# A change to a kernel

A Trainium2 kernel in Tile. Each change is traced through the code before it is run; then its result is given, and at the end why.

## The inputs

From the reference program:

~~~python
D_MODEL = 1024
BATCH = 1
SEQ = 1024
DEPTH = 1
CTX_LEN = 256
GRID_W = 64
D_MIX = 1024
HEAD_DIM = 64
N_Q_HEADS = 8
N_KV_HEADS = 2
Q_PER_KV = N_Q_HEADS // N_KV_HEADS
D_ATTN = N_Q_HEADS * HEAD_DIM
D_KV = N_KV_HEADS * HEAD_DIM
N_GM_GROUPS = 8
GM_GROUP_DIM = 64
D_GM = N_GM_GROUPS * GM_GROUP_DIM
CHUNK = 128
Q_BLOCK = 128
D_IN = D_ATTN + 2 * D_KV + 2 * D_GM
ROPE_THETA = 10000.0
N_EXPERTS = 16
CAPACITY_FACTOR = 2
EXPERT_FF = 2048
EPS = 1e-6
kernel_name = "hybrid_gqa_gmlp_ecmoe_dit_layer"
_drawn_inputs = setup_inputs
def setup_inputs(seed: int = 0) -> dict:
    key = jax.random.key(seed)
    ks = jax.random.split(key, 21)
    f32 = jnp.float32
    L = DEPTH
    def nrm(k, shape, s):
        return jax.random.normal(k, shape, f32) * s
    return {
        "x": nrm(ks[0], (BATCH, SEQ, D_MODEL), 1.0),
        "c": nrm(ks[1], (BATCH, D_MODEL), 1.0),
        "ctx": nrm(ks[2], (BATCH, CTX_LEN, D_MODEL), 1.0),
        "c_ctx": nrm(ks[3], (D_MODEL,), 1.0),
        "w_mod": nrm(ks[4], (L, D_MODEL, 6 * D_MODEL), D_MODEL ** -0.5),
        "b_mod": nrm(ks[5], (L, 6 * D_MODEL), 0.02),
        "g_mix": 1.0 + nrm(ks[6], (L, D_MODEL), 0.02),
        "g_ffn": 1.0 + nrm(ks[7], (L, D_MODEL), 0.02),
        "w_in": nrm(ks[8], (L, D_MODEL, D_IN), D_MODEL ** -0.5),
        "q_gain": 1.0 + nrm(ks[9], (L, HEAD_DIM), 0.02),
        "k_gain": 1.0 + nrm(ks[10], (L, HEAD_DIM), 0.02),
        "v_gain": 1.0 + nrm(ks[11], (L, D_GM), 0.02),
        "w_s": nrm(ks[12], (L, N_GM_GROUPS, CHUNK, CHUNK), CHUNK ** -0.5),
        "b_s": 1.0 + nrm(ks[13], (L, N_GM_GROUPS, CHUNK), 0.02),
        "w_out": nrm(ks[14], (L, D_MIX, D_MODEL), D_MIX ** -0.5),
        "w_router": nrm(ks[15], (L, D_MODEL, N_EXPERTS), D_MODEL ** -0.5),
        "w1": nrm(ks[16], (L, N_EXPERTS, D_MODEL, EXPERT_FF), D_MODEL ** -0.5),
        "w3": nrm(ks[17], (L, N_EXPERTS, D_MODEL, EXPERT_FF), D_MODEL ** -0.5),
        "w2": nrm(ks[18], (L, N_EXPERTS, EXPERT_FF, D_MODEL), EXPERT_FF ** -0.5),
        "g_final": 1.0 + nrm(ks[19], (D_MODEL,), 0.02),
    }
def setup_inputs(seed=0):
    import zlib
    import numpy as np
    out = dict(_drawn_inputs(seed))
    spreads = {}
    factors = {'ctx': 4.481,
     'g_mix': 2.947,
     'g_ffn': 2.778,
     'q_gain': 8.0,
     'k_gain': 8.0,
     'v_gain': 4.111,
     'b_s': 3.405,
     'g_final': 2.832}
    for name, (base, spread) in spreads.items():
        noise = np.random.default_rng([zlib.crc32(name.encode()), seed]).standard_normal(out[name].shape)
        drawn = base * np.exp(spread * noise) if base else spread * noise
        out[name] = __import__('jax').numpy.asarray(drawn.astype(out[name].dtype))
    for name, factor in factors.items():
        out[name] = (out[name] * factor).astype(out[name].dtype)
    return out
~~~

## The kernel

This version passes the check below. Parts that the changes do not touch are left out, as marked.

~~~python
from contextlib import ExitStack
from itertools import chain, cycle
import concourse.bass as bass
import concourse.tile as tile
from concourse import mybir
from concourse._compat import with_exitstack
F32 = mybir.dt.float32
F32R = mybir.dt.float32r
BF = mybir.dt.bfloat16
I32 = mybir.dt.int32
AF = mybir.ActivationFunctionType
OP = mybir.AluOpType
AX = mybir.AxisListType
PSUM = bass.MemoryType.PSUM
P = 128
D = 1024
# ... lines 17 to 20 left out
NK = NT + NC
DJ = D // P
HD = 64
NQ = 8
NKV = 2
QPK = NQ // NKV
# ... lines 27 to 37 left out
def layer(ctx: ExitStack, tc: tile.TileContext, a, out, dbg=None):
    nc = tc.nc
    dbg = dbg or {}
    def pool(name, bufs=1, side=None, **kw):
        return tc.alloc_tile_pool(name=name, bufs=bufs, side=side, reuse_waits="tile", **kw)
    acc = tc.dram_tile([S, D], F32, name="acc")
    xn2d = tc.dram_tile([S, D], F32, name="xn2d")
    consts = pool("consts")
    rawp = pool("rawp", 2, side="right")
    whl = pool("whl", 6, side="right")
    def w_pair():
        return [[whl.tile([P, 2, 512], F32R, name=n) for n in ("whi", "wlo")] for _ in range(2)]
    def w_part(pair, jj):
        return [w[:, jj % 2, :] for w in pair[jj // 2]]
    ident = consts.tile([P, P], F32, name="ident")
    nc.gpsimd.memset(ident, 1.0)
    nc.gpsimd.affine_select(out=ident, in_=ident, compare_op=OP.is_equal, fill=0.0, base=0,
                            pattern=[[-1, P]], channel_multiplier=1)
    sel4 = consts.tile([4, 2], F32, name="sel4")
    nc.vector.tensor_add(sel4, ident[:4, 0:2], ident[:4, 2:4])
# ... lines 58 to 67 left out
    csil = consts.tile([P, DJ, 2], F32, name="csil")
    c4 = consts.tile([P, DJ, 4], F32R, name="c4")
    modc = consts.tile([P, 16, 2], F32, name="modc")
    modl = consts.tile([P, 32], F32, name="modl")
    B1, B2 = modc[:, 0:8, :], modl[:, 8:16]
    G1 = consts.tile([P, DJ, 2], F32, name="G1")
    G2 = consts.tile([P, DJ], F32, name="G2")
    wr = consts.tile([P, DJ, NE], F32, name="wr")
# ... lines 76 to 82 left out
    HA = [mixp.tile([P, 2, DJ, P], F32R, name=f"H{i}") for i in range(2)]
    gms = pool("gms")
    def gm_tiles(dt):
        return [gms.tile([P, 2048], dt, name=f"gm{i}") for i in range(2)]
    kvp = pool("kvp")
    K1 = kvp.tile([P, NKV, NK * P], F32R, name="K1")
    V = kvp.tile([P, NK * NKV, HD], F32, name="V")
# ... lines 90 to 92 left out
    HL = [kvp.tile([P, 4, DJ, P], F32R, name="HL0")]
    def h1_tiles(dt):
        return [kvp.tile([P, 4, DJ, P], dt, name=n) for n in ("HL1", "HH1")]
    def h_part(w, t):
        return (HA[t // 2][:, t % 2] if t < 4 else HH1[:, t - 4]) if w == 0 else HL[t // 4][:, t % 4]
    psA = pool("psA", 1, space=PSUM)
    xs = pool("xs", 1, side="right")
    mS = tc.manual_schedule()
    mS.__enter__()
    vecs = xs.tile([NV, P], F32, name="vecs")
# ... lines 103 to 105 left out
    pv = psA.tile([P, 512], F32, name="tp", bufs=3)
    nc.tensor.transpose(pv[:, :16], vecs[:16], ident[:16, :16])
    nc.scalar.activation(csil.rearrange("p j i -> p i j"), pv[:, :16].rearrange("p (i j) -> p i j", i=2), AF.Silu)
    nc.vector.tensor_copy(c4[:, :, 0:2], csil)
    nc.vector.tensor_sub(c4[:, :, 2:4], csil, c4[:, :, 0:2].bitcast(F32))
    def split_to(hi, lo, src, eng=None):
        nc.scalar.copy(hi, src)
        (eng or nc.vector).tensor_tensor(lo, src, hi.bitcast(F32), op=OP.subtract)
    XS = {}
    gm4 = gm_tiles(F32)
    def x_load(kt):
        XS[kt] = gm4[kt // 2 - 2][:, kt % 2 * D:(kt % 2 + 1) * D] if 4 <= kt < 8 else xs.tile(
            [P, D], F32, name="x", bufs=4)
        nc.sync.dma_start(XS[kt], a["x"][kt * P:(kt + 1) * P, :] if kt < NT else
                          a["ctx"][(kt - NT) * P:(kt - NT + 1) * P, :])
    def x_prep(kt):
        x = XS[kt]
        jk = xs.tile([P, D], BF, name="jk")
        r = xs.tile([P, 1], F32, name="r", bufs=3)
        nc.scalar.activation(jk, x, AF.Square, accum_out=r)
        rsqrt_mean(r, r, D, 1)
        yield
        nc.vector.tensor_scalar(x, x, r, None, op0=OP.mult)
        yield
    def x_steps(kts):
        gs = [x_prep(kt) for kt in kts]
        next(gs[0])
        for g, g2 in zip(gs, gs[1:] + [iter(())]):
            next(g2, None)
# ... lines 135 to 183 stand in the diff
        w = w.rearrange("p t j c -> p (t j c)").rearrange("p (n a b) -> p n a b", n=2, a=4)
        wraw += [w[:, 0], w[:, 1]]
    wraw += [rawp.tile([P, 4, 512], F32, name="raw") for _ in range(2)]
    CB = (2, 3, 0, 1)
    def mod_load(n):
        nc.sync.dma_start(wraw[n], rows(a["w_mod"], n % 2 * 512, 512, CB[n // 2] * 512, 512))
    def mod_rows(n):
        jh = n % 2
        if jh == 0:
            XS["pr"] = psA.tile([P, 512], F32, name="pj", bufs=4)
        pr = XS["pr"]
        pair = w_pair()
        if n < 7:
            for h in range(2):
                split_to(*pair[h], wraw[n][:, h * 2:h * 2 + 2, :])
        for jj in range(4):
            j = jh * 4 + jj
            wh, wl = w_part(pair, jj)
            if n == 7:
                split_to(wh, wl, wraw[n][:, jj, :])
            nc.tensor.matmul(pr[:4, :], c4[:, j, :], wh, start=(j == 0), stop=False)
            nc.tensor.matmul(pr[:4, :], c4[:, j, :], wl, start=False, stop=(j == DJ - 1))
    def mod_columns(n, pr):
        mr = xs.tile([P, 512], F32, name="h", bufs=2)[:4]
        nc.vector.tensor_copy(mr, pr[:4, :])
        for b in range(4):
            nc.tensor.matmul(pm1[:, CB[n] * 4 + b, :], mr[:, b * P:(b + 1) * P], sel4, start=True, stop=True)
    for n in range(2):
        mod_load(n)
    for r0, nr, src in ((16, 8, "g_mix"), (24, 8, "g_ffn"), (32, 48, "b_mod"), (80, 8, "b_s"), (88, 8, "g_final")):
# ... lines 214 to 220 stand in the diff
        mod_rows(n)
        if n == 2:
            pv = psA.tile([P, 512], F32, name="tp", bufs=3)
            nc.tensor.transpose(pv[:, :NV], vecs, ident[:NV, :NV])
            nc.vector.tensor_copy(colv, pv[:, :NV])
            gmixc, gffnc, bmodc, bsc, gfc = (colv[:, i:j] for i, j in ((16, 24), (24, 32), (32, 80), (80, 88), (88, 96)))
        if n % 2 == 0 and n:
            mod_columns(n // 2 - 1, pr)
        pr = XS["pr"]
        if n == 3:
            rkv = wraw[2]
# ... lines 232 to 251 stand in the diff
    for jh in range(2):
        nc.sync.dma_start(wraw[jh], rows(a["w_in"], jh * 512, 512, c0, 512))
# ... lines 254 to 260 stand in the diff
    cosT, sinT = (pa.tile([P, NT, 32], F32, name=n) for n in ("cosT", "sinT"))
    qgb = pa.tile([P, 2, 32], F32, name="qgb")
    kgb = pa.tile([P, HD], F32, name="kgb")
    vgb = pa.tile([P, 512], F32, name="vgb")
    wsT = pa.tile([P, 8, P], F32, name="wsT")
    kraw = pa.tile([P, NK, NKV, HD], F32, name="kraw")
    for kt in (8, 9):
# ... lines 268 to 278 stand in the diff
    nc.sync.dma_start(sinT, a["sin_t"])
    nc.sync.dma_start(kgb, bcast(a["k_gain"], HD))
    nc.sync.dma_start(vgb, bcast(a["v_gain"], 512))
    wsr = pq_.tile([P, 8, P], F32, name="kr")
    nc.sync.dma_start(wsr, a["w_s"].rearrange("g i j -> i g j"))
    NS = 3 * NT
    C0 = (768 + 512, 768, 0)
    plan = {}
    def at(s, k, f, *args):
        plan.setdefault((s, k), []).append((f, args))
    wst = [wb, [None, None], [None, None]]
    wrest = rawp.tile([P, 4, 512], F32, name="raw")
    def w_load(n, jh, jj):
        r0 = jh * 512 + jj * P
        nc.sync.dma_start(wrest[:, jj, :], a["w_in"][r0:r0 + P, C0[n]:C0[n] + 512])
    def w_split(n, jh, jj):
        if jj == 0:
            wst[n][jh] = w_pair()
        split_to(*w_part(wst[n][jh], jj), wrest[:, jj, :], nc.vector if jh and jj % 2 == 0 else nc.gpsimd)
    for n in (1, 2):
        s0 = (n - 1) * NT
        for jj in range(4):
# ... lines 301 to 306 left out
    def g_load(n):
        if n < 64:
            cb, j = divmod(n, DJ)
            nc.sync.dma_start(wg[:, n % 4, :], a["w_mod"][j * P:(j + 1) * P, 2048 + cb * 512:2560 + cb * 512])
    def g_unit(n):
        cb, j = divmod(n, DJ)
        if n < 64:
            if j == 0:
                gs[cb] = pq_.tile([P, 512], F32, name="g", bufs=2)
                nc.scalar.activation(gs[cb], wg[:, n % 4, :], AF.Copy, scale=csil[:, 0, 0:1])
# ... lines 317 to 320 left out
        if j == 2 and cb:
            gs["pm"] = psA.tile([P, 512], F32, name="pk", bufs=1)
            for b_ in range(4):
                nc.tensor.matmul(gs["pm"][:, b_:b_ + 1], gs[cb - 1][:, b_ * P:(b_ + 1) * P], onec, start=True, stop=True)
        if j == 4 and cb:
            c = (cb - 1) * 4
            nc.vector.tensor_tensor(modl[:, c:c + 4], gs["pm"][:, :4], bmodc[:, 16 + c:20 + c], op=OP.add)
# ... lines 328 to 338 left out
    def k_norm(step):
        kv = kraw.rearrange("p t g d -> p (t g) d")
        if step == 0:
            ks["big"] = pq_.tile([P, NK, NKV, HD], F32, name="big")
            ks["ss"] = pq_.tile([P, NK * NKV], F32, name="kss")
            nc.scalar.activation(ks["big"], kraw, AF.Square)
        big, ss = ks["big"], ks["ss"]
        if step == 1:
            nc.vector.tensor_reduce(out=ss, in_=big.rearrange("p t g d -> p (t g) d"), axis=AX.X, op=OP.add)
            rsqrt_mean(ss, ss, HD, NK * NKV)
        if step == 2:
            nc.vector.tensor_tensor(kv, kv, ss.unsqueeze(2).to_broadcast([P, NK * NKV, HD]), op=OP.mult)
        if step == 3:
            nc.vector.tensor_tensor(kv, kv, kgb[:, None, :].to_broadcast([P, NK * NKV, HD]), op=OP.mult)
        if step == 4:
            ks["kr"] = pq_.tile([P, NT, NKV * 2, 32], F32, name="kr")
        tk = big.rearrange("p t g d -> p (t g d)")[:, :NT * 128].rearrange("p (t g s i) -> p t g s i", t=NT, g=NKV, s=2)
        xk = kraw[:, :NT].rearrange("p t g (s i) -> p t g s i", s=2)
        sb = sinT.unsqueeze(2).to_broadcast([P, NT, NKV, 32])
        if step == 4:
            nc.vector.tensor_tensor(ks["kr"], kraw[:, :NT].rearrange("p t g (s i) -> p t (g s) i", s=2),
                                    cosT.unsqueeze(2).to_broadcast([P, NT, NKV * 2, 32]), op=OP.mult)
# ... lines 361 to 367 left out
    def k_pair(t2, step):
        if step == 0:
            kd = ks["kd"] = pq_.tile([P, 2, NKV, 2, HD], F32, name="vp")
            for s_ in range(2):
                kt = t2 * 2 + s_
                src = ks["kr"][:, kt].rearrange("p (g s) i -> p g (s i)", g=NKV) if kt < NT else kraw[:, kt]
                nc.vector.tensor_copy(kd[:, s_], src.unsqueeze(2).to_broadcast([P, NKV, 2, HD]))
        if step == 1:
            pk = psA.tile([P, 512], F32, name="tp", bufs=3)
            ks["pk"] = pk.rearrange("p (g t) -> p g t", g=NKV)
            for s_ in range(2):
                for g in range(NKV):
                    nc.tensor.transpose(pk[:, (g * 2 + s_) * P:(g * 2 + s_ + 1) * P],
                                        ks["kd"][:, s_, g].rearrange("p a d -> p (a d)"), ident)
        kc = K1[:, :, t2 * 2 * P:(t2 + 1) * 2 * P]
        if step == 2:
            nc.scalar.copy(kc, ks["pk"])
# ... lines 385 to 391 left out
    def ws_transposed():
        for h in range(2):
            pw = psA.tile([P, 512], F32, name="tp", bufs=3)
            for g in range(4):
                nc.tensor.transpose(pw[:, g * P:(g + 1) * P], wsr[:, h * 4 + g, :], ident)
            nc.scalar.copy(wsT[:, h * 4:h * 4 + 4, :], pw.rearrange("p (g i) -> p g i", g=4))
    at(0, 7, ws_transposed)
    ps = {}
    vst = {}
    def v_norm(t):
        vg = vst[t] = pq_.tile([P, 512], F32, name="vv", bufs=2)
        nc.scalar.activation(vg, ps[t], AF.Gelu)
# ... lines 404 to 412 left out
    def v_mix(t, hf):
        pm = vst["pm", hf] = psA.tile([P, 512], F32, name="tp", bufs=3).rearrange("p (g s d) -> p g s d", g=4, s=2)
# ... lines 415 to 428 left out
    gmt = gm_tiles(F32)
    gmall = [gmt[t // 4][:, t % 4 * 512:(t % 4 + 1) * 512] for t in range(NT)]
    def u_gate(s):
        u = pq_.tile([P, 512], F32, name="vv", bufs=2)
        nc.scalar.activation(u, ps[s], AF.Gelu)
# ... lines 434 to 444 left out
    def q_norm(t):
        if t == 0:
            qst["tmp"] = pq_.tile([P, NK, NKV, HD], F32, name="big").rearrange("p t g d -> p (t g d)")
        sq = qst["tmp"][:, :512]
        nc.scalar.activation(sq, ps[2 * NT + t] if t < LATE else qst[t].rearrange("p h d -> p (h d)"), AF.Square)
# ... lines 450 to 452 left out
    def q_gain(t):
# ... lines 454 to 458 left out
        if 3 <= t:
            for h in range(NQ):
                nc.scalar.activation(qn[:, h], ps[2 * NT + t][:, h * HD:(h + 1) * HD], AF.Copy,
                                     scale=qst["ss", t][:, h:h + 1])
        else:
            nc.vector.tensor_tensor(qn, ps[2 * NT + t].rearrange("p (h d) -> p h d", h=NQ),
# ... lines 465 to 483 left out
    def q_keep(t):
        qst[t] = V[:, (t - LATE) * NQ:(t - LATE + 1) * NQ]
        nc.scalar.copy(qst[t].rearrange("p h d -> p (h d)"), ps[2 * NT + t])
# ... lines 487 to 505 left out
    hflat = [w.rearrange("p t j c -> p (t j c)") for w in (HL[0], HL[1], HH1)]
    K2 = hflat[0][:, :2560].rearrange("p (g k) -> p g k", g=NKV)
    QAB = [[hflat[0][:, 2560:3072], hflat[0][:, 3072:3584]], [hflat[0][:, 3584:], hflat[1][:, 3584:]]]
    VH, VL = (hflat[i][:, :(1 + 2 * NK * NKV) * HD] for i in (1, 2))
    def k_second(g):
        nc.scalar.copy(K2[:HD, g], K1[:HD, g])
# ... lines 512 to 519 left out
    def v_split():
        hi, lo = (w.rearrange("p (b d) -> p b d", d=HD)[:, 1::2, :] for w in (VH, VL))
        split_to(hi, lo, V)
# ... lines 523 to 530 left out
    def head(u, psum, tags):
        ptile = lambda k: psum.tile([P, 512], F32, name=tags[k][0], bufs=tags[k][1])
        t, g = divmod(u, NKV)
        QA, QB = QAB[0][u % 2], QAB[1][u % 2]
        st = {}
        def double():
            h0, n = (0, NQ) if u == 0 else (g * QPK, QPK)
            nc.scalar.copy(QD[:, h0:h0 + n], qall[t][:, h0 * HD:(h0 + n) * HD].rearrange("p (h d) -> p h d", h=n).unsqueeze(
                2).to_broadcast([P, n, 2, HD]))
        def turn(s):
            if s == 0:
                st["pq"] = ptile(0)
            nc.tensor.transpose(st["pq"][:, s * P:(s + 1) * P], QD[:, g * QPK + HORD[s]].rearrange("p a d -> p (a d)"),
                                ident)
        def high():
            (nc.vector.tensor_copy if u else nc.scalar.copy)(QA, st["pq"])
# ... lines 547 to 566 left out
        def spread(h):
            if h == 0:
                st["pm"] = ptile(0)
            nc.tensor.transpose(st["pm"][:, h * P:(h + 1) * P], st["m4"][:, h:h + 1].to_broadcast([P, P]), ident)
        def done():
            (nc.vector.tensor_copy if u else nc.scalar.copy)(QB[HD:], st["pm"][HD:])
            U[u] = (QA, QB)
        return dict(double=double, turn=turn, high=high, low=low, most=most, top=top, spread=spread, done=done)
    def in_order(f):
        f["double"]()
        yield
        for s in range(QPK):
            f["turn"](s)
# ... lines 580 to 592 left out
    h0 = in_order(head(0, psA, (("tp", 3), ("tp", 3))))
    def head0(n):
        for _ in range(n):
            next(h0, None)
# ... lines 597 to 599 left out
    for s in range(NS):
        n, t = divmod(s, NT)
        p = ps[s] = psA.tile([P, 512], F32, name="pj", bufs=4)
        hh, hl = h_part(0, t), h_part(1, t)
        for j in range(DJ):
            hi, lo = w_part(wst[n][j // 4], j % 4)
            nc.tensor.matmul(p, hh[:, j, :], hi, start=(j == 0), stop=False)
            nc.tensor.matmul(p, hh[:, j, :], lo, start=False, stop=False)
            nc.tensor.matmul(p, hl[:, j, :], hi, start=False, stop=(j == DJ - 1))
            for f, args in plan.pop((s, j), ()):
                f(*args)
    for sk in sorted(plan):
        for f, args in plan[sk]:
            f(*args)
    for _ in h0:
        pass
    pa.release()
    pq_.release()
    pb_ = pool("pb", 1)
    q_keep(NT - 1)
    mS.__exit__(None, None, None)
    psA.release()
# ... lines 622 to 627 stand in the diff
    def row_form(psum, dst, cols, hf, bufs=2):
        pb = psum.tile([P, 512], F32, name="tp", bufs=bufs)
        for jj in range(4):
            j = hf * 4 + jj
            nc.tensor.transpose(pb[:, jj * P:(jj + 1) * P], cols[:, j:j + 1].to_broadcast([P, P]), ident)
        nc.scalar.copy(dst[:, hf * 512:(hf + 1) * 512], pb)
    def gates(step):
        if step == 0:
            U["pr"] = psB.tile([P, 512], F32, name="po", bufs=2)
        for j in range(step * 4, step * 4 + 4):
            nc.tensor.matmul(U["pr"][:, :NE], B2[:, j:j + 1].to_broadcast([P, P]), wr[:, j, :], start=(j == 0),
                             stop=(j == DJ - 1))
        if step == 1:
            nc.vector.tensor_copy(brow, U["pr"][:, :NE])
            nc.vector.scalar_tensor_tensor(G2, modl[:, 16:24], 1.0, gffnc, op0=OP.add, op1=OP.mult)
            nc.vector.tensor_tensor(wr, wr, G2.unsqueeze(2).to_broadcast([P, DJ, NE]), op=OP.mult)
    def scores(u, kt):
        QA, QB = U[u]
        g = u % NKV
        pst = psB.tile([P, 512], F32, name="st", bufs=2)
        nc.tensor.matmul(pst, K1[:, g, kt * P:(kt + 1) * P], QA, start=True, stop=False)
        nc.tensor.matmul(pst, K2[:, g, kt * P:(kt + 1) * P], QB, start=False, stop=True)
        pf = pb_.tile([P, 512], F32, name="pf", bufs=4)
        nc.scalar.activation(pf, pst, AF.Exp, scale=HD ** -0.5)
        return pf
    def halves(pf):
        ph = pb_.tile([P, 512], F32R, name="ph", bufs=LAG)
        nc.scalar.copy(ph, pf)
        pl = pb_.tile([P, 512], F32R, name="pl", bufs=LAG)
        nc.gpsimd.tensor_tensor(pl, pf, ph.bitcast(F32), op=OP.subtract)
        return ph, pl
    def values(u, k, ph, pl, o):
        t, g = divmod(u, NKV)
        if k == 0 and o == 0:
            U["po", u] = psB.tile([P, 512], F32, name="po", bufs=2)
        b = (k * NKV + g) * 2 * HD
        blk = slice(b, b + 2 * HD) if o else slice(b + HD, b + 3 * HD)
        sl = slice(o * 256, (o + 1) * 256)
        for n, (st, mv) in enumerate(((VH, ph), (VL, ph), (VH, pl))):
            nc.tensor.matmul(U["po", u][:, sl], st[:, blk], mv[:, sl], start=(k == 0 and o == 0 and n == 0),
                             stop=(k == NK - 1 and n == 2), skip_group_check=True)
    def divide(u):
        t, g = divmod(u, NKV)
        po = U.pop(("po", u))
        del U[u]
        rec = pb_.tile([P, 256], F32, name="rec", bufs=1)
        nc.scalar.copy(rec[:HD], po[HD:, 0:256])
        nc.scalar.copy(rec[HD:], po[:HD, 256:512])
# ... lines 676 to 683 left out
    def w_out(cb, jh, later=None):
        raw = rawp.tile([P, 4, 512], F32, name="raw")
        nc.sync.dma_start(raw, rows(a["w_out"], jh * 512, 512, cb * 512, 512))
        if later is not None:
            later.append(raw)
            return
        pair = wob[cb][jh] = w_pair()
        for jj in range(4):
            hi, lo = w_part(pair, jj)
            nc.scalar.copy(hi, raw[:, jj, :])
            yield
            nc.vector.tensor_sub(lo, raw[:, jj, :], hi.bitcast(F32))
            yield
    wlast = []
    NU = NT * NKV
    LAG = 5
    parts = {}
    side = chain(w_out(0, 0), q_late(NT - 2), w_out(0, 1), q_late(NT - 1), w_out(1, 0), w_out(1, 1, wlast))
    CT, CP = {}, {"ps": psB}
    def c_load(t, step):
        if step == 0:
            CT["x", t] = CP["p"].tile([P, D], F32, name="xr", bufs=3)
            nc.sync.dma_start(CT["x", t], a["x"][t * P:(t + 1) * P, :])
        if step == 1:
            m = (raw5 if t else rawp).tile([P, 2, DJ, P], F32R, name="raw")
            mh, ml = CT["m", t] = m[:, 0], m[:, 1]
            split_to(mh[:, :4, :], ml[:, :4, :], qall[t].rearrange("p (j t) -> p j t", j=4), nc.gpsimd)
        if step == 2:
            CT["g"] = CP["ps"].tile([P, 512], F32, name="tp", bufs=2 if t else 1)
            for jj in range(4):
                nc.tensor.transpose(CT["g"][:, jj * P:(jj + 1) * P], gmall[t][:, jj * P:(jj + 1) * P], ident)
        mh, ml = CT["m", t] if step else (None, None)
        if step == 3:
            nc.scalar.copy(mh[:, 4:, :], CT["g"].rearrange("p (j t) -> p j t", j=4))
        if step == 4:
            nc.vector.tensor_sub(ml[:, 4:, :], CT["g"].rearrange("p (j t) -> p j t", j=4), mh[:, 4:, :].bitcast(F32))
    C_AT = 12
    HEAD = {(0, 0): (("turn", 0), ("turn", 1)), (0, 1): (("turn", 2), ("turn", 3), ("high",), ("low",)),
            (1, 1): (("most", 0),), (2, 0): (("most", 1),), (2, 1): (("most", 2),), (3, 0): (("most", 3),),
# ... lines 723 to 729 stand in the diff
        if (kt, half) == (6, 0) and u + 2 < NU:
            H[u + 2] = head(u + 2, psB, (("tp", 1), ("ap", 3)))
            H[u + 2]["double"]()
        if u and (kt, half) in SIDE:
# ... lines 734 to 739 stand in the diff
    H = {1: head(1, psB, (("tp", 1), ("ap", 3)))}
    for i in range(NU * NK + LAG):
        u, kt = divmod(i, NK)
        if fresh:
            parts[i - 1] = halves(fresh)
        fresh = scores(u, kt) if i < NU * NK else None
        place(u, kt, 0)
        next(fin, None)
        if i >= LAG:
            values(*divmod(i - LAG, NK), *parts[i - LAG], 0)
        place(u, kt, 1)
        if i >= LAG:
            v, k = divmod(i - LAG, NK)
            values(v, k, *parts.pop(i - LAG), 1)
            if k == NK - 1:
                fin = divide(v)
                next(fin)
        if i >= NU * NK - C_AT and (i - NU * NK + C_AT) % 2 == 0 and i < NU * NK - C_AT + 8:
            c_load(0, 1 + (i - NU * NK + C_AT) // 2)
    for _ in fin:
        pass
    for _ in side:
        pass
    for t in range(NT):
        dump(f"o{t}", qall[t])
    mB.__exit__(None, None, None)
# ... lines 766 to 772 stand in the diff
    rt = pool("rt", side="right")
    pe_ = pool("pe", 1, side="right")
    psC = pool("psC", 1, space=PSUM)
# ... lines 776 to 782 stand in the diff
                            pattern=[[1, P]], channel_multiplier=-1)
    ones_bf = pc_.tile([P, P], BF, name="ones_bf")
    nc.vector.memset(ones_bf, 1.0)
    slots = rt.tile([P, CAP], BF, name="slots")
    nc.gpsimd.iota(slots, pattern=[[1, CAP]], base=1, channel_multiplier=0, allow_small_or_imprecise_dtypes=True)
    info = rt.tile([P, NT, NE, 5], BF, name="info")
    pos = rt.tile([P, NT, NE], BF, name="pos")
    for t in range(NT):
        nc.vector.memset(info[:, t, :, 0:1], float(t))
    pio = pc_.tile([P, 1], F32, name="pio")
    nc.gpsimd.iota(pio, pattern=[[0, 1]], base=0, channel_multiplier=1, allow_small_or_imprecise_dtypes=True)
# ... lines 794 to 809 left out
    def sort_chunk(t, src):
# ... lines 811 to 818 left out
        for q in range(4):
            (nc.scalar.copy if q == 3 else nc.vector.tensor_copy)(x[:, q * 32:(q + 1) * 32], l[q * 32:q * 32 + NE, :])
# ... lines 821 to 843 left out
    def c_proj(t, k, j):
        j0, n = c_cuts(t)[k]
        if j == 0:
            CT["ps", k] = psC.tile([P, 512], F32, name="pj", bufs=3)
        ps, (mh, ml) = CT["ps", k][:, :n * P], CT["m", t]
        c0 = j0 % 4 * P
        hi, lo = (w[:, c0:c0 + n * P] for w in w_part(wob[j0 // 4][j // 4], j % 4))
        nc.tensor.matmul(ps, mh[:, j, :], hi, start=(j == 0), stop=False)
        nc.tensor.matmul(ps, mh[:, j, :], lo, start=False, stop=False)
        nc.tensor.matmul(ps, ml[:, j, :], hi, start=False, stop=(j == DJ - 1))
    def c_half(t, k):
# ... lines 855 to 858 left out
        y = CT["ps", k][:, :n * P]
        nc.vector.tensor_tensor(y, y, gt1b[:, j0 * P:(j0 + n) * P], op=OP.mult)
# ... lines 861 to 864 left out
    def c_mean(t, k):
        sq = CT["sq", t]
        if k == 0:
            nc.vector.tensor_scalar(sq[:, 0:1], sq[:, 0:1], 1.0, D * EPS, op0=OP.mult, op1=OP.add)
        else:
# ... lines 870 to 874 left out
            nc.vector.tensor_scalar(sq[:, 1:2], sq[:, k:k + 1], sq[:, 0:1], 1.0 / D, op0=OP.add, op1=OP.mult)
            nc.gpsimd.tensor_tensor(sq[:, 2:3], sq[:, 1:2], mhalf[:, :1], op=OP.pow)
    def c_norm(t):
        xr = CT["x", t]
        nc.sync.dma_start(acc[t * P:(t + 1) * P, :], xr)
        xn = pc_.tile([P, D], F32, name="xn", bufs=2)
        nc.scalar.mul(xn, xr, CT["sq", t][:, 2:3])
        nc.sync.dma_start(xn2d[t * P:(t + 1) * P, :], xn)
    def c_turn(t, k):
        CT["t"] = psC.tile([P, 512], F32, name="tp", bufs=2)
        j0, n = c_cuts(t)[k]
        for jj in range(n):
            nc.tensor.transpose(CT["t"][:, jj * P:(jj + 1) * P], CT["x", t][:, (j0 + jj) * P:(j0 + jj + 1) * P], ident)
    def c_copy(t, k):
        n = c_cuts(t)[k][1]
        CT["xT"] = pc_.tile([P, 4, P], F32, name="xT", bufs=2)
        nc.scalar.copy(CT["xT"][:, :n], CT["t"][:, :n * P].rearrange("p (j t) -> p j t", j=n))
    def c_logits(t, k):
        if k == 0:
            CT["pl", t] = psC.tile([P, 512], F32, name="pr", bufs=3)
        j0, n = c_cuts(t)[k]
        for jj in range(n):
            j = j0 + jj
            nc.tensor.matmul(CT["pl", t][:, :NE], CT["xT"][:, jj, :], wr[:, j, :], start=(j == 0), stop=(j == DJ - 1))
    def c_soft(t, step):
        if step == 0:
# ... lines 901 to 904 left out
            nc.scalar.activation(lg, lg, AF.Exp, bias=st[:, 0:1], accum_out=st[:, 1:2])
# ... lines 906 to 909 left out
        if step == 2:
            dst = pc_.tile([P, 32], F32, name="adl", bufs=2)
            nc.vector.transpose(dst, affs32[:, t:t + 2, :].rearrange("p t e -> p (t e)"))
            if t == NT - 1:
                CT["last"] = sort_chunk(t, dst)
            else:
                CT["run"] = chain(CT["run"], sort_chunk(t, dst))
    def c_sort(n):
        for _ in range(n):
            next(CT["run"], None)
    pools = {"raw1": rawp, "raw2": raw2, "raw4": raw4, "pe": pe_, "raw5": raw5, "gt": gtp, "mix": mixp, "gm": gms}
    r1, r2, r4, r5, r6 = (((f"raw{k}", "raw"),) for k in (1, 2, 4, 5, 6))
    m1, m2, m3, m4 = ((w,) for w in (("mix", "H0"), ("gm", "gm0"), ("mix", "H1"), ("gm", "gm1")))
    ONCE = {3: (("pe", "thl"), ("pe", "ye")), 12: (("gt", "gt2b"), ("pe", "xc")), 16: (("pd", "xa"),)}
# ... lines 924 to 926 left out
    NQT = NE * 4
    BLK, HALF = [], []
    for i in range(NQT + 1):
        if i < NQT:
            e, q = divmod(i, 4)
            for w in ("w1", "w3"):
                for jh in range(2):
                    HALF += [(len(BLK), hf, i, w, jh * 2 + hf) for hf in range(2)]
                    BLK.append(rows(a[w][e], jh * 512, 512, q * 512, 512))
        if i:
            e, q = divmod(i - 1, 4)
            if i == NQT - 1:
                ACC = len(BLK)
                BLK += [rows(acc, k * 256, 256, 0, D) for k in range(NT // 2)]
            for fh in range(2):
                HALF += [(len(BLK), hf, i, "w2", fh * 2 + hf) for hf in range(2)]
                BLK.append(rows(a["w2"][e], q * 512 + fh * 256, 256, 0, D))
    NB = len(BLK)
    raws, after = {}, {}
    PLACE = [ONCE.get(n) for n in range(len(BLK))]
    for n, pl in zip([n for n in range(len(BLK)) if n not in ONCE], chain(FIRST, cycle(TURN))):
        PLACE[n] = pl
    users = {}
    for n in range(len(BLK)):
# ... lines 951 to 953 left out
        us.append(n)
    after = {k: [n for p, n in after if p == k] for k, _ in after}
    LATER = 12
    after[None].remove(LATER)
    early, mid, behind = ([n for n in after[None] if any(p in ps for p, _ in PLACE[n])] for ps in (
        ("raw1", "raw2", "pe"), ("mix", "gm", "raw5", "raw4"), ("pd", "raw6")))
    def load(n, gate=None):
# ... lines 961 to 968 left out
        for k, tl in enumerate(tls):
            nc.sync.dma_start(flat(tl).rearrange("p (j c) -> p j c", j=m), BLK[n][:, k * m:(k + 1) * m, :])
        raws[n] = ts if len(ts) == 2 else [ts[0][:, hf * 2:hf * 2 + 2, :] for hf in range(2)]
    pairs, freed, held = {}, [], []
    LP = 1
    def split(m, eng=None):
        if m < len(HALF):
            n, hf = HALF[m][:2]
            pairs[m] = [whl.tile([P, 2, 512], F32R, name=nm) for nm in ("whi", "wlo")]
            if len(PRE) <= m < len(HALF) - LP:
                split_to(*pairs[m], raws[n][hf], eng)
            else:
                for j in range(2):
                    split_to(*(w[:, j, :] for w in pairs[m]), raws[n][hf][:, j, :], eng)
            if hf:
                del raws[n]
                for k in after.get(n, ()):
                    if m < len(PRE):
                        freed.append(k)
                    elif m <= 5:
                        behind.insert(0, k)
                    elif k == ACC:
                        held.append(k)
                    else:
                        load(k)
    CP["p"], CP["ps"] = pc_, psC
# ... lines 995 to 1018 stand in the diff
                at(t, sk, f, t, 1)
        if t + 1 < NT:
            for p_, step in ((0, 0), (3, 1), (11, 2), (12, 3), (13, 4)):
# ... lines 1022 to 1028 stand in the diff
    for n, sk in zip(mid, ((4, 8), (5, 8), (NT - 1, 0), (NT - 1, 0), (NT - 1, 0), (NT, 0), (NT, 1), (NT, 1))):
        at(*sk, load, n)
    for m, sk in enumerate(PRE):
        at(*sk, split, m, nc.gpsimd)
    at(NT, 3, lambda: load(freed.pop(0)))
    c_load(0, 0)
    for t in range(NT):
        for p_ in range(16):
            if p_ < DJ or t < NT - 1:
                c_proj(t, *divmod(p_, DJ))
            else:
                for j in (p_ * 2 % DJ, p_ * 2 % DJ + 1):
                    c_proj(t, p_ // 4 - 1, j)
            for f, args in plan.pop((t, p_), ()):
                f(*args)
    for p_ in range(16):
        for f, args in plan.pop((NT, p_), ()):
            f(*args)
        if p_ < 8:
            c_sort(TAIL[p_])
    for n, _ in enumerate(CT["last"]):
        if n >= CAP // 32:
            c_sort(1)
    c_sort(99)
    S3, F = TOP["x"], TOP["f"]
    def parts(dst3, src):
# ... lines 1055 to 1071 left out
    pth = psC.tile([P, 512], F32, name="pr", bufs=3)
    nc.tensor.transpose(pth[:, 0:NE], vstar.to_broadcast([NE, P]), ident[:NE, :NE])
# ... lines 1074 to 1077 left out
    pp_ = psC.tile([P, 512], F32, name="pr", bufs=3)
# ... lines 1079 to 1084 left out
    above = pc_.tile([P, 1, NE], BF, name="above")
# ... lines 1086 to 1088 left out
    pst = parts(info, affs)
    for _ in range(3):
        next(pst)
# ... lines 1092 to 1095 left out
    psC.release()
# ... lines 1097 to 1102 left out
    for nm, n in (("xa", 2 * D), ("xb", 2 * D), ("xe", D), ("s", 512), ("row", 2 + 2 * NT)):
# ... lines 1104 to 1108 left out
    def choose(e, step, hfs=(0, 1)):
        if step == 0:
            if 0 in hfs:
                CH["oh"] = rt.tile([P, NT, CAP], BF, name="oh", bufs=1)
            cs = slice(hfs[0] * 4, hfs[-1] * 4 + 4)
# ... lines 1114 to 1116 left out
        if step == 1:
            px = CH["px"] = psD.tile([P, 512], F32, name="tp", bufs=2)
            for c in range(NT):
                nc.tensor.matmul(px[:, :5], CH["oh"][:, c, :], info[:, c, e, :], start=(c == 0), stop=(c == NT - 1))
        if step == "rows":
            px = psD.tile([P, 512], F32, name="tp", bufs=2)
# ... lines 1123 to 1134 left out
    XE, G = {}, {}
    def gather(e):
        G["xe"] = pd.tile([P, D], F32, name="xe", bufs=1)
        nc.gpsimd.indirect_dma_start(out=G["xe"], out_offset=None, in_=xn2d,
                                     in_offset=bass.IndirectOffsetOnAxis(ap=idx[:, e:e + 1], axis=0))
    def x_turn(e, hf):
        if hf == 0:
            t = pd.tile([P, 2, DJ, P], F32R, name="xa" if e % 2 else "xb")
            XE[e] = t[:, 0], t[:, 1]
        G["pt", hf] = psD.tile([P, 512], F32, name="tp", bufs=2)
        for jj in range(4):
            nc.tensor.transpose(G["pt", hf][:, jj * P:(jj + 1) * P],
                                G["xe"][:, (hf * 4 + jj) * P:(hf * 4 + jj + 1) * P], ident)
    def x_scale(hf):
        G["xf", hf] = (rt.tile([P, 512], F32, name="oh") if hf else G["xe"][:, :512]).rearrange("p (j t) -> p j t", j=4)
        for jj in range(4):
            j, p = hf * 4 + jj, G["pt", hf][:, jj * P:(jj + 1) * P]
            if hf:
                nc.vector.tensor_scalar(G["xf", hf][:, jj, :], p, G2[:, j:j + 1], B2[:, j:j + 1], op0=OP.mult, op1=OP.add)
            else:
                nc.scalar.activation(G["xf", hf][:, jj, :], p, AF.Identity, scale=G2[:, j:j + 1], bias=B2[:, j:j + 1])
    def x_split(e, hf):
        hs = slice(hf * 4, hf * 4 + 4)
        split_to(XE[e][0][:, hs, :], XE[e][1][:, hs, :], G["xf", hf], X_ENG)
# ... lines 1159 to 1163 left out
    def h_turn(i):
        G["ph"] = psD.tile([P, 512], F32, name="tp", bufs=2)
        for k in range(4):
            nc.tensor.transpose(G["ph"][:, k * P:(k + 1) * P], G["s"][:, k * P:(k + 1) * P], ident)
    def h_high(i):
        t = pe_.tile([P, 2, 4, P], F32R, name="thl" if i < NQT - 1 else "ye")
        G["th", i], G["tl", i] = t[:, 0], t[:, 1]
        nc.scalar.copy(G["th", i], G["ph"].rearrange("p (j t) -> p j t", j=4))
    def h_low(i):
        nc.vector.tensor_sub(G["tl", i], G["ph"].rearrange("p (j t) -> p j t", j=4), G["th", i].bitcast(F32))
    def y_scale(e, cb):
        if cb == 0:
            G["ye"] = pe_.tile([P, D], F32, name="ye")
        sl = slice(cb * 512, (cb + 1) * 512)
        nc.vector.scalar_tensor_tensor(G["ye"][:, sl], PY[e][cb], gate[:, e:e + 1], G["gt2b"][:, sl], op0=OP.mult, op1=OP.mult)
# ... lines 1179 to 1181 left out
    def final_gain(hf):
        if hf == 0:
            G["gf"] = pd.tile([P, D], F32, name="xe", bufs=1)
            G["row"] = pd.tile([P, 2 + 2 * NT], F32, name="row")
        row_form(psD, G["gf"], gfc, hf)
    def last_gather():
        G["ar"] = pd.tile([P, D], F32, name="xb")
# ... lines 1189 to 1192 left out
    def z_square(t):
        r = G["row"][:, 2 + t:3 + t]
        jk = rt.tile([P, D], BF, name="oh", bufs=1)
        nc.scalar.activation(jk, z_chunk(t), AF.Square, scale=D ** -0.5, accum_out=r)
        nc.gpsimd.tensor_scalar(r, r, EPS, None, op0=OP.add)
        nc.gpsimd.tensor_tensor(r, r, mhalf[:, :1], op=OP.pow)
    def gain_psum():
        G["gfp"] = []
        for hf in range(2):
            G["gfp"].append(psD.tile([P, 512], F32, name="tp", bufs=2))
            nc.scalar.copy(G["gfp"][hf], G["gf"][:, hf * 512:(hf + 1) * 512])
    def z_late(t):
        z, r = z_chunk(t), G["row"][:, 2 + t:3 + t]
        if t % 2:
            if t == 7:
                nc.vector.tensor_scalar(r, r, 1.0, None, op0=OP.mult)
            nc.scalar.activation(z, z, AF.Copy, scale=r)
            nc.gpsimd.tensor_tensor(z, z, G["gf"], op=OP.mult)
        else:
            for hf in range(2):
                sl = slice(hf * 512, (hf + 1) * 512)
                nc.vector.scalar_tensor_tensor(z[:, sl], z[:, sl], r, G["gfp"][hf], op0=OP.mult, op1=OP.mult)
# ... lines 1215 to 1218 left out
    def g_row(hf):
        if hf == 0:
            G["gt2b"] = gtp.tile([P, D], F32, name="gt2b")
# ... lines 1222 to 1225 left out
    H_STEPS = {0: (9, 13, 13, 14), 1: (9, 11, 12, 14), NQT - 2: (9, 13, 14, 15), NQT - 1: (7, 8, 9, 9)}
    CHOOSE = (1, 6, 7)
    G_ROW = ((3, 9), (3, 11))
    for hf in range(2):
# ... lines 1230 to 1239 left out
    for i in range(NQT):
        at(i, 5 if i < NQT - 1 else 3, silu, i)
        steps = H_STEPS.get(i, H_STEPS[1])
        steps = [divmod(i * 12 + k, 12) if i < NQT - 1 else (i, k) for k in steps]
# ... lines 1244 to 1260 left out
        pw = psD.tile([P, 512], F32, name="tp", bufs=2)
        for _ in range(n):
            nc.tensor.matmul(pw, XE["w"][:, 0, :P], XE["w"][:, 0, :], start=True, stop=True)
    XE["w"] = pairs[0][0]
    for hf in range(2):
# ... lines 1266 to 1269 left out
    for _ in pst:
# ... lines 1271 to 1281 left out
    for b in range(4):
        nm, n = (("tp", 2), ("tp", 2), ("py0", 1), ("py1", 1))[b]
        pts.append(psD.tile([P, 512], F32, name=nm, bufs=n))
# ... lines 1285 to 1288 left out
    def first_high(b):
        for j in (2 * b, 2 * b + 1):
            nc.scalar.activation(XE[0][0][:, j, :], pts[b][:, j % 2 * P:(j % 2 + 1) * P], AF.Identity,
                                 scale=G2[:, j:j + 1], bias=B2[:, j:j + 1])
# ... lines 1293 to 1309 left out
    last = {}
    for h, (n, hf, i, w, part) in enumerate(HALF):
# ... lines 1312 to 1324 left out
        if w == "w2":
# ... lines 1326 to 1328 left out
            hi, lo = (x.rearrange("p a b -> p (a b)") for x in pr)
            th, tl = (G[n, i - 1][:, part, :] for n in ("th", "tl"))
            fst, lst = q == 0 and part == 0, q == 3 and part == 3
            for cb in range(2):
                sl = slice(cb * 512, (cb + 1) * 512)
# ... lines 1334 to 1353 left out
    def y_last(cb):
        sl = slice(cb * 512, (cb + 1) * 512)
        py, ar = PY[NE - 1][cb], G["ar"][:, sl]
        nc.vector.scalar_tensor_tensor(py, py, gate[:, NE - 1:], G["gt2b"][:, sl], op0=OP.mult, op1=OP.mult)
# ... lines 1358 to 1363 left out
    for cb in range(2):
        sl = slice(cb * 512, (cb + 1) * 512)
        for part in range(4):
            hi, lo = (x.rearrange("p a b -> p (a b)") for x in last[part])
# ... lines 1368 to 1413 left out
~~~

## The check

Each version is built for the chip and then run in the instruction-level simulator with its race detector on. The run must end, and the outputs must be finite and agree with the reference within bounds. A version can fail by a data race, a semaphore race, a deadlock, NaN or inf, wrong values, a read of memory that it has not written, or a refusal by the build. The simulator fills memory that was never written with NaN and refuses most reads of bytes that still belong to an earlier tile. Tile gives a tile its slot at its first write; tiles of one tag take their slots in the order in which the code first writes them, while other ready work may be reordered; a deadlock over slots is found when the kernel is built. The race detector takes semaphore waits and drains, with what follows from them, as order. Queue order serves between TensorE's matmuls and transposes, except in the row-tile case below; on another engine it does not order a compute instruction's write after an earlier compute instruction's read, whatever the distance. It also counts as data races, when nothing orders them, two engines on one PSUM bank and 32-partition quadrant, reads included; two matmuls from different row tiles of one tiling mode into one bank and quadrant; and two Pool instructions in which different Q7 cores both read or both write the same 16 partitions, the cores being counted from each operand's start partition. A wait on an engine's compute instruction covers its earlier compute instructions. Most reads of SBUF or PSUM bytes last written under another tensor's name are refused, padding included.

## Change 1, to the kernel above

~~~diff
--- before.py
+++ after.py
@@ -135,49 +135,55 @@
             yield
             next(g)
             yield
-    LOW_P = ((2, 4, 6), (), ())
-    def modulate(g, n, j):
-        i = 1 if g == 2 else 0
-        pt = psA.tile([P, 512], F32, name="tp", bufs=3)[:, :n * P]
-        for t in range(n):
-            nc.tensor.transpose(pt[:, t * P:(t + 1) * P], XS[g * 4 + t][:, j * P:(j + 1) * P], ident)
-        h = xs.tile([P, 512], F32, name="h", bufs=2)[:, :n * P]
-        pv, hv = (w.rearrange("p (t c) -> p t c", t=n) for w in (pt, h))
-        parts = [(slice(0, 2), HA[0]), (slice(2, 4), HA[1])] if g == 0 else [(slice(0, n), HH1 if g == 1 else HHC[0])]
-        nc.scalar.activation(h, pt, AF.Identity, scale=G1[:, j, i:i + 1], bias=B1[:, j, i:i + 1])
-        for t, hi in parts:
-            nc.vector.tensor_copy(hi[:, :, j, :], hv[:, t])
-        for t, hi in parts:
-            (nc.gpsimd if j in LOW_P[g] else nc.vector).tensor_tensor(HL[g][:, t, j, :], hv[:, t], hi[:, :, j, :].bitcast(F32),
-                                                                      op=OP.subtract)
-    def kv_group(g, side, steps):
-        n = 2 if g == 2 else 4
-        ps = [psA.tile([P, 512], F32, name="pj", bufs=4) for _ in range(n)]
+    GROUPS = ((0,), (1, 2), (3, 4))
+    def h_pair(q, j):
+        if q == 4:
+            return XS["ctx"][:, j % 4, 0], XS["ctx"][:, j % 4, 1]
+        if q < 2:
+            return HA[q][:, :, j, :], HL[0][:, q * 2:q * 2 + 2, j, :]
+        return HH1[:, q * 2 - 4:q * 2 - 2, j, :], HL[1][:, q * 2 - 4:q * 2 - 2, j, :]
+    def turn(g, j):
+        pt = XS["pt", g, j] = psA.tile([P, 512], F32, name="tp", bufs=3)
+        for i, kt in enumerate(2 * q + t for q in GROUPS[g] for t in range(2)):
+            nc.tensor.transpose(pt[:, i * P:(i + 1) * P], XS[kt][:, j * P:(j + 1) * P], ident)
+    def modulate(g, j):
+        if ("pt", g, j) not in XS:
+            turn(g, j)
+        n = len(GROUPS[g]) * 2 * P
+        pt = XS.pop(("pt", g, j))
+        h = xs.tile([P, 512], F32, name="h", bufs=2)
+        for i, sl in ((0, slice(0, 2 * P)), (1, slice(2 * P, n))) if g == 2 else ((0, slice(0, n)),):
+            nc.scalar.activation(h[:, sl], pt[:, sl], AF.Identity, scale=G1[:, j, i:i + 1], bias=B1[:, j, i:i + 1])
+        hv = h.rearrange("p (q t c) -> p q t c", q=2, t=2)
+        for k, q in enumerate(GROUPS[g]):
+            nc.vector.tensor_copy(h_pair(q, j)[0], hv[:, k])
+        for k, q in enumerate(GROUPS[g]):
+            hi, lo = h_pair(q, j)
+            nc.vector.tensor_tensor(lo, hv[:, k], hi.bitcast(F32), op=OP.subtract)
+    def kv_group(g, side):
+        kts = [2 * q + t for q in GROUPS[g] for t in range(2)]
+        ps = [psA.tile([P, 512], F32, name="pj", bufs=4) for _ in kts]
         if g == 0:
-            modulate(g, n, 0)
-            modulate(g, n, 1)
+            modulate(g, 0)
+            modulate(g, 1)
             split_to(*wkv2, rkv[:, 2:4, :])
         for j in range(DJ):
             if j + 2 < DJ:
-                modulate(g, n, j + 2)
+                modulate(g, j + 2)
             elif g < 2:
                 if g == 1 and j + 2 == DJ:
-                    gmc = [w.rearrange("p (t j c) -> p t j c", t=2, j=DJ) for w in gm_tiles(F32R)]
-                    HHC.append(gmc[0])
-                    HL.append(gmc[1])
-                modulate(g + 1, 4 if g == 0 else 2, j + 2 - DJ)
-            for t in range(n):
-                hh = (HHC[0][:, t] if g == 2 else h_part(0, g * 4 + t))[:, j, :]
-                hl = HL[g][:, t, j, :]
-                nc.tensor.matmul(ps[t][:, :256], hh, wkv[j // 4][0][:, j % 4, :], start=(j == 0), stop=False)
-                nc.tensor.matmul(ps[t][:, :256], hh, wkv[j // 4][1][:, j % 4, :], start=False, stop=False)
-                nc.tensor.matmul(ps[t][:, :256], hl, wkv[j // 4][0][:, j % 4, :], start=False, stop=(j == DJ - 1))
-            for _ in range(steps[j]):
+                    XS["ctx"] = gms.tile([P, 2048], F32R, name="gm0").rearrange("p (s w t c) -> p s w t c", s=4, w=2, t=2)
+                modulate(g + 1, j + 2 - DJ)
+            for i, kt in enumerate(kts):
+                hh, hl = (w[:, kt % 2, :] for w in h_pair(kt // 2, j))
+                nc.tensor.matmul(ps[i][:, :256], hh, wkv[j // 4][0][:, j % 4, :], start=(j == 0), stop=False)
+                nc.tensor.matmul(ps[i][:, :256], hh, wkv[j // 4][1][:, j % 4, :], start=False, stop=False)
+                nc.tensor.matmul(ps[i][:, :256], hl, wkv[j // 4][0][:, j % 4, :], start=False, stop=(j == DJ - 1))
+            for _ in range(2 if g == 0 and j < 2 else 1):
                 next(side, None)
-        for t in range(n):
-            kt = g * 4 + t
-            nc.scalar.copy(kraw[:, kt], ps[t][:, :128].rearrange("p (g d) -> p g d", g=NKV))
-            nc.scalar.copy(V[:, kt * NKV:(kt + 1) * NKV], ps[t][:, 128:256].rearrange("p (g d) -> p g d", g=NKV))
+        for i, kt in enumerate(kts):
+            nc.scalar.copy(kraw[:, kt], ps[i][:, :128].rearrange("p (g d) -> p g d", g=NKV))
+            nc.scalar.copy(V[:, kt * NKV:(kt + 1) * NKV], ps[i][:, 128:256].rearrange("p (g d) -> p g d", g=NKV))
     pm1 = psA.tile([P, 512], F32, name="pk", bufs=1)[:, :32].rearrange("p (b i) -> p b i", i=2)
     wraw = [rawp.tile([P, 4, 512], F32, name="raw") for _ in range(2)]
     for w in h1_tiles(F32):
@@ -214,7 +220,7 @@
         nc.sync.dma_start(vecs[r0:r0 + nr], a[src].rearrange("(r p) -> r p", p=P))
     for n in range(2, 8):
         mod_load(n)
-    for kt in range(4):
+    for kt in range(2):
         x_load(kt)
     pr = None
     for n in range(8):
@@ -232,20 +238,21 @@
             for h in range(2):
                 nc.sync.dma_start(rkv[:, h * 2:h * 2 + 2, :].rearrange("p a b -> p (a b)").rearrange(
                     "p (j c) -> p j c", j=4), rows(a["w_in"], h * 512, 512, 512, 256))
-            for kt in range(4, 8):
+            for kt in range(2, 8):
                 x_load(kt)
     wkv = w_pair()
-    xst = x_steps(range(4))
+    xst = x_steps((0, 1))
+    next(xst)
     next(xst)
     mod_columns(3, pr)
-    for _ in range(2):
-        next(xst)
+    for _ in xst:
+        pass
+    for j in range(3):
+        turn(0, j)
+    split_to(*wkv[0], rkv[:, 0:2, :])
     nc.vector.tensor_tensor(modc, pm1, bmodc[:, :16].unsqueeze(2).to_broadcast([P, 16, 2]), op=OP.add)
     nc.vector.scalar_tensor_tensor(G1, modc[:, 8:16, :], 1.0, gmixc.unsqueeze(2).to_broadcast([P, DJ, 2]),
                                    op0=OP.add, op1=OP.mult)
-    for _ in xst:
-        pass
-    split_to(*wkv[0], rkv[:, 0:2, :])
     c0 = 768 + 512
     wraw = [rawp.tile([P, 4, 512], F32, name="raw") for _ in range(2)]
     wb = [w_pair() for _ in range(2)]
@@ -254,7 +261,7 @@
     def w_steps():
         for jh in range(2):
             for jj in range(4):
-                split_to(*w_part(wb[jh], jj), wraw[jh][:, jj, :], nc.gpsimd)
+                split_to(*w_part(wb[jh], jj), wraw[jh][:, jj, :])
                 yield
     wkv2 = wkv[1]
     wkv = [[w.rearrange("p a b -> p (a b)").rearrange("p (j c) -> p j c", j=4) for w in h] for h in wkv]
@@ -268,11 +275,9 @@
         x_load(kt)
     hl1, HH1 = h1_tiles(F32R)
     HL.append(hl1)
-    HHC = []
-    kv_group(0, x_steps(range(4, 8)), (1, 1, 2, 2, 2, 1, 1, 1))
-    ws = chain(x_steps((8, 9)), w_steps())
-    kv_group(1, ws, (1,) * 8)
-    kv_group(2, ws, (1,) * 8)
+    ws = chain(x_steps(range(2, 6)), x_steps(range(6, 10)), w_steps())
+    for g in range(3):
+        kv_group(g, ws)
     xs.release()
     pq_ = pool("pq", 1, side="right")
     nc.sync.dma_start(cosT, a["cos_t"])
@@ -622,6 +627,8 @@
     def dump(name, tl):
         if name in dbg:
             nc.gpsimd.dma_start(dbg[name], tl)
+    gtp = pool("gtp", side="right")
+    gt1b = gtp.tile([P, D], F32, name="gt2b")
     psB = pool("psB", 1, space=PSUM)
     mB = tc.manual_schedule()
     mB.__enter__()
@@ -723,7 +730,7 @@
             (3, 1): (("most", 4),), (4, 0): (("most", 5),), (5, 1): (("most", 6),), (6, 1): (("most", 7),),
             (7, 0): (("most", 8),), (7, 1): (("most", 9), ("top",)),
             (9, 0): (("spread", 0), ("spread", 1), ("spread", 2), ("spread", 3), ("done",))}
-    SIDE = ((0, 0), (4, 1), (8, 1))
+    SIDE = ((1, 0), (3, 1), (9, 1))
     GATES = ((1, 0), (2, 0))
     fresh, fin, nxt = None, iter(()), None
     def place(u, kt, half):
@@ -734,6 +741,8 @@
             next(side, None)
         if u == 0 and (kt, half) in GATES:
             gates(GATES.index((kt, half)))
+        if u == NU - 1 and half == 0 and kt in (2, 4):
+            row_form(psB, gt1b, modl[:, 0:8], kt // 4, 1)
         if u + 1 < NU:
             for name, *args in HEAD.get((kt, half), ()):
                 H[u + 1][name](*args)
@@ -766,7 +775,6 @@
     psB.release()
     pb_.release()
     kvp.release()
-    gtp = pool("gtp", side="right")
     raw2 = pool("raw2", 3, side="right")
     raw4 = pool("raw4", 2, side="right")
     raw5 = pool("raw5", 2)
@@ -776,7 +784,6 @@
     pc_ = pool("pc", 1, side="right")
     w4 = [raw4.tile([P, 4, 512], F32R, name="raw") for _ in range(2)]
     wob[1][1] = [[w[:, h * 2:h * 2 + 2, :] for w in w4] for h in range(2)]
-    gt1b = gtp.tile([P, D], F32, name="gt2b")
     upper = pc_.tile([P, P], BF, name="upper")
     nc.gpsimd.memset(upper, 1.0)
     nc.gpsimd.affine_select(out=upper, in_=upper, compare_op=OP.is_gt, fill=0.0, base=0,
@@ -995,24 +1002,23 @@
     mC = tc.manual_schedule()
     mC.__enter__()
     CT["run"] = iter(())
-    SORTS = (2, 2, 2, 2, 2, 1, 1, 1, 2, 2, 2, 2, 2, 2, 2, 1)
+    SORTS = (2, 2, 2, 2, 2, 1, 1, 1, 1, 2, 2, 2, 2, 2, 2, 1)
+    SORTS_LAST = SORTS[:9] + (1, 1, 1, 1, 1, 0, 0)
     PRE = ((7, 9), (7, 10))
     MEAN, NORM = (2, 1), (2, 6)
     TAIL = (2, 1, 1, 0, 0, 1, 1, 1)
     plan = {}
-    for hf in range(2):
-        at(0, 2 + 2 * hf, row_form, psC, gt1b, modl[:, 0:8], hf)
     for jj in range(4):
         at(0, 2 * jj + 1, lambda jj: split_to(*w_part(wob[1][1], jj), wlast[0][:, jj, :]), jj)
     for t in range(NT):
         last = t == NT - 1
         cuts = len(c_cuts(t)) - 1
         for sk, f, *args in (
-                ((t, 7), c_half, t, 0), ((t, 9), c_turn, t, 0), ((t, 10), c_copy, t, 0), ((t, 10), c_mean, t, 0),
-                ((t, 12), c_logits, t, 0), ((t, 15), c_half, t, cuts), ((t + 1, 1), c_turn, t, cuts),
-                ((t + 1, 2), c_copy, t, cuts), ((t + 1, MEAN[last]), c_mean, t, cuts), ((t + 1, NORM[last]), c_norm, t),
-                ((t + 1, 4), c_logits, t, cuts), ((t + 1, 5), c_soft, t, 0), ((t + 1, 6), c_soft, t, 1),
-                ((t + 1, 7), c_soft, t, 2)):
+                ((t, 7), c_half, t, 0), ((t, 10), c_turn, t, 0), ((t, 11), c_copy, t, 0), ((t, 11), c_mean, t, 0),
+                ((t, 13), c_logits, t, 0), ((t, 15), c_half, t, cuts), ((t + 1, 2), c_turn, t, cuts),
+                ((t + 1, 3), c_copy, t, cuts), ((t + 1, MEAN[last]), c_mean, t, cuts), ((t + 1, NORM[last]), c_norm, t),
+                ((t + 1, 5), c_logits, t, cuts), ((t + 1, 6), c_soft, t, 0), ((t + 1, 7), c_soft, t, 1),
+                ((t + 1, 8), c_soft, t, 2)):
             at(*sk, f, *args)
         if last:
             for sk, f in ((11, c_half), (13, c_turn), (14, c_copy), (14, c_mean), (15, c_logits)):
@@ -1022,7 +1028,7 @@
                 at(t, p_, c_load, t + 1, step)
         if t:
             for p_ in range(16):
-                at(t, p_, c_sort, SORTS[p_])
+                at(t, p_, c_sort, (SORTS_LAST if last else SORTS)[p_])
         if t < len(early):
             at(t, 0, load, early[t])
     at(NT, 4, load, LATER)
~~~

### Trace

**1. Hunks, in order.**
- 135-183: `GROUPS` regroups row tiles as {0,1}, {2..5}, {6..9}. `turn` and `modulate` use PSUM `tp`. `HHC` and `HL[2]` give way to one `gm0` tile, `XS["ctx"]`. All low halves are on Vector.
- 214-251: x loads are regrouped, `xst` covers tiles 0 and 1, three `turn(0, j)` run early, and `split_to(*wkv[0], ...)` moves up.
- 254-278: `w_steps` uses Vector, and `ws` chains two `x_steps`.
- 622: `gtp` and `gt1b` move ahead of `psB`.
- 723, 734: `SIDE` shifts, and `row_form(psB, gt1b, ...)` runs in the last unit with `bufs=1`.
- 766, 776: the old `gtp` and `gt1b` go.
- 995-1028: the psC `row_form` goes, and the c_* steps and `SORTS` shift.

**2. Are the x tiles scaled before they are transposed?** `x_steps((0, 1))` takes two `next` calls, then the drain loop scales tile 1. `turn(0, j)` comes after that. In group 0 the trips j=0..5 give 2+2+1+1+1+1 = 8 `next` calls. Four tiles need two yields each, so the 8th call scales tile 5. `modulate(1, 0)` is written in trip j=6, just after.
Calls 9 and 10 prepare tiles 6 and 7 and scale 6. Group 1's j=0..5 are calls 11 to 16, and call 16 scales tile 9. `modulate(2, 0)` comes at j=6, so it meets the scaled rows. Calls 17 to 24 are the eight `w_steps`, and 26 calls are made in all.

**3. Is `gm0` free for the context halves?** `gm4[kt // 2 - 2]` puts x tiles 4 and 5 in gm0, 6 and 7 in gm1. Group 1 reads 4 and 5, with its last transposes in `modulate(1, 7)` at j=5. `XS["ctx"]` is made at j=6 and is first written by `modulate(2, 0)`. gm1 is not reallocated, so tiles 6 and 7 survive.
Shape: 4·2·2·128 = 2048. Index `j % 4` is rewritten by `modulate(2, j+4)`, written in trip j+2, after the matmuls of trip j, and Tile orders the write after those reads.

**4. Are the shapes and pads right?** With g=0 only `h[:, 0:256]` and `pt[:, 0:256]` are written, and only `hv[:, 0]` is read. With g=2 the columns 0..255 use index i=0 and 256..511 use i=1, matching tiles 6,7 and 8,9. `h_pair(2, j)` writes `HH1[:, 0:2]` and `HL[1][:, 0:2]`, the places `h_part` reads for t=4,5. Vector writing F32R to SBUF is already done by `split_to`.

**5. Can the psA slots lock?** `tp` has three slots, and `turn(0, 0..2)` fills them. `modulate(0, 0..2)` pops each before `turn(0, 3)` is written. `pj` has four: group 0 takes two, and groups 1 and 2 take four each, released by copies written at the end of the previous group. x loads 8 and 9 take the slots of tiles 0 and 1, whose last readers are at group 0, j=5. No later printed SP DMA is needed by those readers, so this closes.

**6. The moved `gtp`.** The right-hand order rawp, whl, gtp, raw2 is unchanged. It adds 4 KiB during attention. The total cannot be formed because pool lines are left out.

**7. `row_form` in psB: is its single slot free?** psB holds `st` 2, `po` 2, `tp` 1 and `ap` 3, which is 8 banks; the Trainium skill's PSUM page gives eight per partition. So `tp` has one slot.
NU = 8·2 = 16 and NK = 10, so NU·NK = 160. The last unit, u=15, covers i=150..159. There `kt in (2, 4)` is i=152 and i=154, at half 0, and `kt // 4` gives halves 0 and 1.
The other `tp` user at that point is `c_load(0, ...)`. Its guard starts at i=148 with `C_AT = 12`, every second trip, with step `1 + (i - 148) // 2`:
- i=148: step 1.
- i=150: step 2, `CT["g"] = CP["ps"].tile(... name="tp", bufs=2 if t else 1)`, then four transposes.
- i=152: step 3, `nc.scalar.copy(mh[:, 4:, :], CT["g"]...)`.
- i=154: step 4, `nc.vector.tensor_sub(ml[:, 4:, :], CT["g"]...)`.

These calls stand at the end of the loop body, after both `place` calls. So at i=152 `place(15, 2, 0)` runs `row_form` while both readers of `CT["g"]` are still to come.

**8. Does that wait close on itself?** The new `pb` is of tag `tp` and is first written by `row_form`'s transposes. They need the slot of `CT["g"]`, which is freed only after step 3 on Scalar and step 4 on Vector.
`row_form` ends with `nc.scalar.copy(dst[...], pb)`, written at i=152 before step 3's `nc.scalar.copy`. The region is inside `mB = tc.manual_schedule()`, so the Scalar order is taken as written, and the PSUM page calls the Scalar queue strict FIFO.
The cycle is:
- The row_form transposes wait for the release of `CT["g"]`.
- That release waits for step 3's Scalar copy (and step 4, which reads its `mh`).
- Step 3's copy stands behind row_form's Scalar copy.
- Row_form's Scalar copy waits for the row_form transposes.

Could the slot have come free by another path? Head tiles cannot help: `u + 1 < NU` is false at u=15, and unit 15's own `spread` and `done` ran at i=149, before step 2. Nothing else frees `CT["g"]`. The old code had no `tp` user between steps 2 and 4, because its `row_form` ran in psC.
Only a scheduler that moved step 3 ahead of row_form's copy would escape, and that goes against the manual region.

**9. Remaining places.** `SIDE` still gives three `next(side)` calls per unit for u=1..15. `gt1b` is written in psB's phase, before its reader `c_half(0, 0)`. The C steps each move one slot later in step: turn 10, copy 11, logits 13, then 2, 3, 5, 6, 7, 8, so producers still precede consumers. The lines of `c_half` and `sort_chunk` left out are not judged.

**10. Weighing.** The regrouped projection holds up. The single psB `tp` slot is claimed at i=152 while its holder's readers at i=152 and i=154 are queued behind the claimant's own Scalar copy. That cycle does not depend on timing, and a deadlock over slots is found at the build, before any simulated access. The forecast is a deadlock; the remaining doubt is whether the manual region keeps each engine's written order.

Verdict before the run: it deadlocks (chance of passing: 10 in 100).

### Result

The version deadlocked.

~~~text
DeadlockException: Deadlock detected!
Tile tp_5386 (needed by I-5387, InstMatmult from kernel.py::639) is waiting for a slot of tag 'tp' (without tag= or offset=, a tile's tag is its name) of pool 'psB' (bufs=1); all of that tag's slots are held by tp_5357.
If the tiles on a line above must be live at the same time, raise bufs= for their tag or give some of them another tag.
  line 1416, in kernel: with tile.TileContext(nc) as tc:
~~~

## Trying a fix

Step 8 found it: `tp_5386`, with `bufs=1` in `psB`, is the `row_form` tile at i=152, and its holder `tp_5357` is `CT["g"]`. A repair must place both `row_form` calls after `c_load` step 4 at i=154; adding a slot would need a ninth bank.

~~~diff
--- before.py
+++ after.py
@@ -742,6 +742,6 @@
         if u == 0 and (kt, half) in GATES:
             gates(GATES.index((kt, half)))
-        if u == NU - 1 and half == 0 and kt in (2, 4):
-            row_form(psB, gt1b, modl[:, 0:8], kt // 4, 1)
+        if u == NU - 1 and half == 0 and kt in (6, 8):
+            row_form(psB, gt1b, modl[:, 0:8], kt // 8, 1)
         if u + 1 < NU:
             for name, *args in HEAD.get((kt, half), ()):
~~~

The calls now stand at i=156 and i=158, after both readers of `CT["g"]` at i=152 and i=154. `kt // 8` gives halves 0 and 1, and the second tile waits only for the first one's Scalar copy. No printed `tp` user of `psB` remains after i=154, and space is unchanged. The remaining risk is a fault hidden behind the build stop: the shifted sort and C steps beside left-out lines. Chance of passing: 77 in 100.

The patched version passed the check.

The run confirms that the fault is gone and that nothing else in the change fails the check; the patched version was not run on a chip. The patch cures the fault and keeps `row_form` in `psB`, giving up only its earlier place. The try's "must place both `row_form` calls after `c_load` step 4" is too strong: both at the head of i=150 would also precede that holder's first write, a place no run tested.

## Why change 1 failed

The message names the wait: a tile waits while all slots of its tag are held. A slot comes free only after its tile's last reader. When, inside a manual schedule and with a single slot, a claimant's own reader precedes the holder's readers in the written order of one engine that the schedule orders, that wait cannot end. Before the change `row_form` ran in `psC`, so no `tp` tile was first written in `psB` between steps 2 and 4.

On a chip. The build stops while the instructions are being ordered, so no program exists and nothing reaches a chip.

The trace in hindsight. The forecast was right. Steps 7 and 8 decided it, and the message's `psB` and `bufs=1` confirm the single slot. The patched version passed with only the place of `row_form` changed, so step 10's doubt about written order in the manual region is settled as far as the deadlock goes.

Two wordings are too wide. Step 3's "gm1 is not reallocated" holds only through the projection groups: `gmt = gm_tiles(F32)` takes it again later. Step 9's "The C steps each move one slot later" is false: `c_half` stays at 7 and 15, the second `c_mean` keeps `MEAN`, `c_norm` keeps `NORM`, and the extra steps of the last tile stay where they were. Steps 6 and 9 leave the hidden pool lines, `c_half` and `sort_chunk` unjudged; the pass shows that the check finds no fault there.

To carry over. When a change moves a call into another phase's single-buffered PSUM tag inside a manual schedule, list that tag's other tiles with the trips of their first write and last reader, and check that the new tile's use lies wholly before or wholly after each of them in the written order of the shared engines. Check also that no reader of the earlier tile waits for work queued behind the new tile's.
